# Moving the reload half of the hidden-activation DRAM round trips (h and g) from the SP queue to the GpSimd queue, with the related queue orders adjusted

A Trainium2 kernel in raw Bass, reviewed for correctness before it was run.

## The reference

~~~python
import math
import jax, jax.numpy as jnp
from jax import lax
import numpy as np
D_MODEL = 1024
BATCH = 1
SEQ = 256
DEPTH = 2
MIX_A = 512
SGU_GROUPS = 4
SGU_DG = MIX_A // SGU_GROUPS
CHUNK = 128
N_Q_HEADS = 8
N_KV_HEADS = 2
HEAD_DIM = 64
GQ = N_Q_HEADS // N_KV_HEADS
MIX_B = N_Q_HEADS * HEAD_DIM
MIX_WIDTH = MIX_A + MIX_B
WINDOW = 128
BLOCK = 128
N_BUCKETS = 32
MAX_DISTANCE = 128
D_FF = 2816
IN_COLS = 2 * MIX_A + MIX_B + 2 * N_KV_HEADS * HEAD_DIM
EPS = 1e-6
NEG_INF = -1e30
kernel_name = "hybrid_sgu_swa_macaron_encoder"
def _rmsnorm(x, g):
    x32 = x.astype(jnp.float32)
    inv = lax.rsqrt(jnp.mean(x32 * x32, axis=-1, keepdims=True) + EPS)
    return (x32 * inv).astype(x.dtype) * g
def _swiglu(h, w_in, w_out):
    gu = h @ w_in
    gate, up = jnp.split(gu, 2, axis=-1)
    return (jax.nn.silu(gate) * up) @ w_out
def _t5_bucket(rel):
    nb = N_BUCKETS // 2
    ret = (rel > 0).astype(np.int32) * nb
    n = np.abs(rel)
    max_exact = nb // 2
    large = max_exact + (np.log(np.maximum(n, 1).astype(np.float32) / max_exact)
                         / math.log(MAX_DISTANCE / max_exact) * (nb - max_exact)).astype(np.int32)
    large = np.minimum(large, nb - 1)
    return ret + np.where(n < max_exact, n, large).astype(np.int32)
def _spatial_gating(a_proj, norm_g, w_s, b_s):
    B, S, _ = a_proj.shape
    z = jax.nn.gelu(a_proj)
    u, v = jnp.split(z, 2, axis=-1)
    v = _rmsnorm(v.reshape(B, S, SGU_GROUPS, SGU_DG), norm_g.reshape(SGU_GROUPS, SGU_DG))
    vc = v.reshape(B, S // CHUNK, CHUNK, SGU_GROUPS, SGU_DG)
    s = jnp.einsum('gpq,bcqgd->bcpgd', w_s, vc) + b_s.T[:, :, None]
    return u * s.reshape(B, S, MIX_A)
def _windowed_gqa(q, k, v, q_g, k_g, sink, rel_bias):
    B, S, _ = q.shape
    nB = S // BLOCK
    q = _rmsnorm(q.reshape(B, S, N_Q_HEADS, HEAD_DIM), q_g)
    k = _rmsnorm(k.reshape(B, S, N_KV_HEADS, HEAD_DIM), k_g)
    v = v.reshape(B, S, N_KV_HEADS, HEAD_DIM)
    pad = ((0, 0), (BLOCK, BLOCK), (0, 0), (0, 0))
    kp = jnp.pad(k, pad).reshape(B, nB + 2, BLOCK, N_KV_HEADS, HEAD_DIM)
    vp = jnp.pad(v, pad).reshape(B, nB + 2, BLOCK, N_KV_HEADS, HEAD_DIM)
    kw = jnp.concatenate([kp[:, :-2], kp[:, 1:-1], kp[:, 2:]], axis=2)
    vw = jnp.concatenate([vp[:, :-2], vp[:, 1:-1], vp[:, 2:]], axis=2)
    qb = q.reshape(B, nB, BLOCK, N_KV_HEADS, GQ, HEAD_DIM)
    s = jnp.einsum('bnqhgd,bnkhd->bnhgqk', qb, kw).astype(jnp.float32) * (HEAD_DIM ** -0.5)
    rel = np.arange(3 * BLOCK)[None, :] - BLOCK - np.arange(BLOCK)[:, None]
    bias = rel_bias[_t5_bucket(rel)]
    bias = jnp.transpose(bias, (2, 0, 1)).reshape(N_KV_HEADS, GQ, BLOCK, 3 * BLOCK).astype(jnp.float32)
    key_pos = np.arange(nB)[:, None] * BLOCK + np.arange(3 * BLOCK)[None, :] - BLOCK
    valid = (np.abs(rel) <= WINDOW)[None] & ((key_pos >= 0) & (key_pos < S))[:, None, :]
    s = jnp.where(jnp.asarray(valid)[None, :, None, None], s + bias, NEG_INF)
    sink_l = sink.astype(jnp.float32).reshape(N_KV_HEADS, GQ)[None, None, :, :, None, None]
    m = jnp.maximum(jnp.max(s, axis=-1, keepdims=True), sink_l)
    p = jnp.exp(s - m)
    p = p / (jnp.sum(p, axis=-1, keepdims=True) + jnp.exp(sink_l - m))
    o = jnp.einsum('bnhgqk,bnkhd->bnqhgd', p.astype(vw.dtype), vw)
    return o.reshape(B, S, MIX_B)
def setup_inputs(seed: int = 0) -> dict:
    key = jax.random.key(seed)
    ks = jax.random.split(key, 20)
    f = jnp.float32
    nrm = lambda k, shape, scale: jax.random.normal(k, shape, f) * scale
    gain = lambda k, shape: 1.0 + 0.05 * jax.random.normal(k, shape, f)
    return {
        "x": jax.random.normal(ks[0], (BATCH, SEQ, D_MODEL), f),
        "ffn1_norm": gain(ks[1], (DEPTH, D_MODEL)),
        "ffn1_w_in": nrm(ks[2], (DEPTH, D_MODEL, 2 * D_FF), D_MODEL ** -0.5),
        "ffn1_w_out": nrm(ks[3], (DEPTH, D_FF, D_MODEL), D_FF ** -0.5),
        "mix_norm": gain(ks[4], (DEPTH, D_MODEL)),
        "w_mix_in": nrm(ks[5], (DEPTH, D_MODEL, IN_COLS), D_MODEL ** -0.5),
        "sgu_norm": gain(ks[6], (DEPTH, MIX_A)),
        "sgu_w": nrm(ks[7], (DEPTH, SGU_GROUPS, CHUNK, CHUNK), 0.5 * CHUNK ** -0.5),
        "sgu_b": gain(ks[8], (DEPTH, SGU_GROUPS, CHUNK)),
        "q_norm": gain(ks[9], (DEPTH, HEAD_DIM)),
        "k_norm": gain(ks[10], (DEPTH, HEAD_DIM)),
        "sink": nrm(ks[11], (DEPTH, N_Q_HEADS), 0.5),
        "rel_bias": nrm(ks[12], (N_BUCKETS, N_Q_HEADS), 0.5),
        "w_mix_out": nrm(ks[13], (DEPTH, MIX_WIDTH, D_MODEL), MIX_WIDTH ** -0.5),
        "ffn2_norm": gain(ks[14], (DEPTH, D_MODEL)),
        "ffn2_w_in": nrm(ks[15], (DEPTH, D_MODEL, 2 * D_FF), D_MODEL ** -0.5),
        "ffn2_w_out": nrm(ks[16], (DEPTH, D_FF, D_MODEL), D_FF ** -0.5),
    }
def reference(x, ffn1_norm, ffn1_w_in, ffn1_w_out, mix_norm, w_mix_in, sgu_norm, sgu_w, sgu_b,
              q_norm, k_norm, sink, rel_bias, w_mix_out, ffn2_norm, ffn2_w_in, ffn2_w_out):
    for l in range(DEPTH):
        x = x + 0.5 * _swiglu(_rmsnorm(x, ffn1_norm[l]), ffn1_w_in[l], ffn1_w_out[l])
        h = _rmsnorm(x, mix_norm[l])
        p = h @ w_mix_in[l]
        a_proj = p[..., :2 * MIX_A]
        q = p[..., 2 * MIX_A:2 * MIX_A + MIX_B]
        kv_w = N_KV_HEADS * HEAD_DIM
        k = p[..., 2 * MIX_A + MIX_B:2 * MIX_A + MIX_B + kv_w]
        v = p[..., 2 * MIX_A + MIX_B + kv_w:]
        out_a = _spatial_gating(a_proj, sgu_norm[l], sgu_w[l], sgu_b[l])
        out_b = _windowed_gqa(q, k, v, q_norm[l], k_norm[l], sink[l], rel_bias)
        x = x + jnp.concatenate([out_a, out_b], axis=-1) @ w_mix_out[l]
        x = x + 0.5 * _swiglu(_rmsnorm(x, ffn2_norm[l]), ffn2_w_in[l], ffn2_w_out[l])
    return x
_drawn_inputs = setup_inputs
def setup_inputs(seed=0):
    import zlib
    import numpy as np
    out = dict(_drawn_inputs(seed))
    spreads = {}
    factors = {'sgu_norm': 3.929, 'q_norm': 8.0, 'k_norm': 8.0, 'sink': 8.0}
    for name, (base, spread) in spreads.items():
        noise = np.random.default_rng([zlib.crc32(name.encode()), seed]).standard_normal(out[name].shape)
        drawn = base * np.exp(spread * noise) if base else spread * noise
        out[name] = __import__('jax').numpy.asarray(drawn.astype(out[name].dtype))
    for name, factor in factors.items():
        out[name] = (out[name] * factor).astype(out[name].dtype)
    return out
~~~

## The kernel before

This version passed the check below.

Parts that the change does not touch are left out, as marked.

~~~python
from contextlib import ExitStack
import numpy as np
import concourse.bass as bass
from concourse import mybir
F32 = mybir.dt.float32
F32R = mybir.dt.float32r
BF16 = mybir.dt.bfloat16
ACT = mybir.ActivationFunctionType
ALU = mybir.AluOpType
AX_X = mybir.AxisListType.X
P = 128
EPS = 1e-6
NEG_INF = -1e30
WINDOW = 128
N_BUCKETS = 32
MAX_DISTANCE = 128
SLOTS = 5
RAW = 5
UNIT = 2048
FC = 256
OUT_TILES = (4, 6, 0, 2)
QUADS = (3, 7)
SINGLES = (0, 1, 2, 5, 6, 9, 10)
TERMS = ("B11", "T1", "T2", "T3", "B22", "B21", "T4")
MIX = ("KV", "Q0", "Q1", "V0", "V1", "U0", "U1", "M0", "M1", "M2", "M3")
LAYERS = 2
# ... lines 27 to 55 left out
MADE, USED = whole(stage_made), whole(stage_used)
NTH_MADE = {u: i for i, u in enumerate(MADE)}
NTH_USED = {u: i for i, u in enumerate(USED)}
# ... lines 59 to 62 left out
LAST_READ = {"B11": "T4", "B12": "T3", "B21": "T4", "B22": "B22"}
# ... lines 64 to 76 left out
RAW_SLOT, RAW_BEFORE, RAW_COUNT = places()
RAW_OF = {"B11": "B11", "B21": "B21", "B22": "B22", "T1": "B11", "T2": "B11", "T4": "B11", "T3": "B12"}
HT_SLOT = {0: 0, 1: 1, 2: 0, 5: 1, 3: 0, 4: 1, 6: 0, 9: 1, 7: 0, 8: 1, 10: 0}
HT_BEFORE = {5: 1, 6: 3, 9: 4, 3: 5, 7: 9}
# ... lines 81 to 84 left out
def n_made(u):
    return NTH_MADE[u] + 1
def n_used(u):
    return NTH_USED[u] + 1
def counts(of_stage):
# ... lines 90 to 94 left out
SILU_ORDER = counts(lambda s: both((0, 1, 2, 5, 3, 6, 9, 7, 10)))
H_ORDER = SILU_ORDER
HT_ORDER = H_ORDER
HT_PSUM_ORDER = counts(lambda s: [(c, t) for c in (0, 10) if not by_trip(s, c) for t in range(2)])
TRIP_ORDER = counts(lambda s: [(c,) for c in (0, 1, 2, 5, 3, 6, 9, 7) if by_trip(s, c)])
TRIP_B_ORDER = counts(lambda s: [(c,) for c in QUADS])
GU_ORDER = counts(lambda s: [(c,) for c in SINGLES])
ADD_ORDER = counts(lambda s: [(c, n) for c in QUADS for n in ("T1", "T3", "T2", "T4")])
SNAP_ORDER = counts(lambda s: [(c, n) for c in QUADS for n in ("s1", "s2", "s3")])
SUM_ORDER = counts(lambda s: [(c, n) for c in QUADS for n in ("up1", "up0", "gate0")])
# ... lines 105 to 128 left out
FILLS = ["k0", "k1", "q0", "q1", "p0a", "p0b", "p1a", "p1b", "p2a", "p2b", "p3a", "p3b"]
ROW_HALVES = (slice(0, 64), slice(64, 128))
BY_ACT = [n for n in FILLS if not n.endswith("b")]
BY_DVE = [n for n in FILLS if n.endswith("b") or n[0] in "kq"]
PROJ = ["KV", "Q", "V", "U"]
TAKEN = ["KV0", "KV1", "Q0", "Q1", "V0", "V1", "U0", "U1"]
NORMED = ["K0", "K1", "Q0", "Q1", "V0", "V1"]
def encoder(nc, x, ffn1_norm, ffn1_w_in, ffn1_w_out, mix_norm, w_mix_in, sgu_norm, sgu_w, sgu_b,
            q_norm, k_norm, sink, rel_bias, w_mix_out, ffn2_norm, ffn2_w_in, ffn2_w_out, out):
    _, S, D = x.shape
    DEPTH = ffn1_w_in.shape[0]
    DFF = ffn1_w_out.shape[1]
    NCH = DFF // FC
    MIX_A = sgu_norm.shape[1]
    NG = sgu_w.shape[1]
    HD = q_norm.shape[1]
    NH = sink.shape[1]
    KT = D // P
# ... lines 147 to 153 left out
    RELS = 2 * S - 1
    COPIES = 16
    x_rows = nc.dram_tensor("x_rows", (2, P, D // 2), F32, kind="Internal").ap()
    h_rows = nc.dram_tensor("h_rows", (2, P, 2 * FC), F32, kind="Internal").ap()
    g_rows = nc.dram_tensor("g_rows", (P, 2 * FC), F32, kind="Internal").ap()
    a_rows = nc.dram_tensor("a_rows", (DEPTH, 2, P, MIX_A), F32, kind="Internal").ap()
    bias_rows = nc.dram_tensor("bias_rows", (NH, COPIES, RELS), F32, kind="Internal").ap()
    with ExitStack() as ctx:
        def sb(name, shape, dt=F32):
            return ctx.enter_context(nc.sbuf_tensor(name, shape, dt))
        def bank(name):
            return ctx.enter_context(nc.psum_tensor(name, [P, 512], F32))
        def sem(name):
            return ctx.enter_context(nc.semaphore(name))
# ... lines 168 to 207 left out
        NROW = 60
# ... lines 209 to 211 left out
        G_Q, G_K, G_B = 3 * KT, 3 * KT + 1, 3 * KT + 2
# ... lines 213 to 225 left out
        U = [bank("U0"), bank("U1")]
        TR = [bank("TR0"), bank("TR1")]
        BANKS = {0: U, 1: TR, 2: U, 5: U, 6: [U[1], TR[1]], 9: [U[1], TR[1]], 10: [TR[1], U[0]]}
        QUAD_BANKS = {3: (TR[0], U[0], TR[1]), 7: (TR[0], U[1], U[0])}
        acc = [[bank("C0"), bank("C1")], [bank("D0"), bank("D1")]]
        C0, C1 = acc[0]
        PROJ_BANK = {"KV0": U[0], "KV1": U[1], "Q0": C0, "Q1": C1, "V0": U[0], "V1": U[1],
                     "U0": acc[1][0], "U1": U[0]}
        PV, SG = acc[1][1], U[1]
        HT = {0: [C1, acc[1][1]], 10: [TR[0], U[1]]}
# ... lines 236 to 318 left out
        def slot_before(u):
            i = NTH_MADE[u] - SLOTS
            return None if i < 0 else n_used(MADE[i])
        def n_tran(L, q, t, half):
            return L * 12 + (4 * q + 2 * t + half + 1)
# ... lines 324 to 328 left out
        def n_x_new(L, ph, t, half):
            return L * 12 + (4 * (ph + 1) + 2 * t + half + 1)
        def n_h_rest(n):
            s, c = next(k for k, v in TRIP_ORDER.items() if v == n)
            return HT_ORDER[s, c, 1]
        def n_inv(L, q, t):
# ... lines 335 to 339 left out
        def _(sp):
            def free(load):
                if RAW_BEFORE[load] is not None:
                    sp.wait_ge(lo_ready, n_made(freed_by(RAW_BEFORE[load])))
                return raw[:, RAW_SLOT[load], :]
            def load(u, parts):
                dst = free(u)
                for d, src in parts(dst):
                    sp.dma_start(d, src).then_inc(unit_loaded[RAW_SLOT[u]], 16)
            def load_in(s, c, u):
                def parts(dst):
                    d = dst.rearrange("p (k g n) -> p k g n", k=4, g=2)
                    for g in range(2):
                        yield d[:, :, g, :], w_in[s % 2][s // 2, :, 4 * u:4 * u + 4, g * DFF + c * FC:g * DFF + (c + 1) * FC]
                load((s, "in", c, u), parts)
            def load_block(s, c, name):
                def parts(dst):
                    d = dst.rearrange("p (k n) -> p k n", k=4)
                    k0, col = 4 * (name[1] == "2"), DFF * (name[2] == "2") + c * FC
                    for i in range(2):
                        yield d[:, 2 * i:2 * i + 2, :], w_in[s % 2][s // 2, :, k0 + 2 * i:k0 + 2 * i + 2, col:col + 2 * FC]
                load((s, "sum", c, name), parts)
            def load_first(L, u, parts=(0, 1)):
                unit = (2 * L, "in", 0, u)
# ... lines 364 to 366 left out
                for part in parts:
                    done, ks = (first_loaded[u], unit_loaded[RAW_SLOT[unit]])[part], slice(2 * part, 2 * part + 2)
                    for g in range(2):
                        sp.dma_start(d[:, ks, g, :], w_in[0][L, :, 4 * u + 2 * part:4 * u + 2 * part + 2,
                                                             g * DFF:g * DFF + FC]).then_inc(done, 16)
            def load_out(s, c):
                def parts(dst):
# ... lines 374 to 387 left out
                        yield dst[:, kk * D:(kk + 1) * D], mix_out[L, :, OUT_TILES[i] + kk, :]
                load((2 * L, "mix", f"M{i}"), parts)
            def store_a(L, t):
                sp.wait_ge(a_turned, L * 2 + (t + 1))
                sp.dma_start(a_rows[L, t], qs[:, t, :]).then_inc(a_stored, 16)
            def load_a(L, t):
                sp.wait_ge(a_stored, L * 32 + 16 * (t + 1))
                for j in range(4):
                    src = bass.AP(a_rows.tensor, (2 * L + t) * P * MIX_A + j * P,
                                  [[MIX_A, 32], [32 * MIX_A, 4], [1, P]])
                    sp.dma_start(gv[32 * j:32 * j + 32, t, :].rearrange("p (i n) -> p i n", i=4), src
                                 ).then_inc(a_loaded[t], 16)
            def store_h(s, c):
                n = TRIP_ORDER[s, c]
                sp.wait_ge(h_turned, n)
                if n > 2:
                    sp.wait_ge(h_loaded, 64 * (n - 2))
                sp.dma_start(h_rows[n % 2], h_turns).then_inc(h_stored, 16)
            def load_h(s, c):
                n = TRIP_ORDER[s, c]
                sp.wait_ge(h_stored, 16 * n)
                if n > 1:
                    sp.wait_ge(hT_lo_done, n_h_rest(n - 1))
                for g in range(4):
                    src = bass.AP(h_rows.tensor, TRIP_ORDER[s, c] % 2 * P * 2 * FC + g * P, [[2 * FC, 32], [32 * 2 * FC, 4], [1, P]])
                    sp.dma_start(h_cols[32 * g:32 * g + 32, :].rearrange("p (i n) -> p i n", i=4), src
                                 ).then_inc(h_loaded, 16)
            def store_g(s, c):
                n = TRIP_B_ORDER[s, c]
                sp.wait_ge(g_turned, n)
                if n > 1:
                    sp.wait_ge(g_loaded, 64 * (n - 1))
                sp.dma_start(g_rows, g_turns).then_inc(g_stored, 16)
            def load_g(s, c):
                sp.wait_ge(g_stored, 16 * TRIP_B_ORDER[s, c])
                for g in range(4):
                    src = bass.AP(g_rows.tensor, g * P, [[2 * FC, 32], [32 * 2 * FC, 4], [1, P]])
                    sp.dma_start(g_cols[32 * g:32 * g + 32, :].rearrange("p (i n) -> p i n", i=4), src
                                 ).then_inc(g_loaded, 16)
            def trip_of_x(n):
                for half in range(2):
                    sp.wait_ge(x_turned, 2 * n + half + 1)
                    sp.dma_start(x_rows[half], x_turns[:, half, :]).then_inc(x_stored[half], 16)
                for half in range(2):
                    sp.wait_ge(x_stored[half], 16 * (n + 1))
                    for g in range(4):
                        src = bass.AP(x_rows.tensor, half * P * 512 + g * P, [[512, 32], [32 * 512, 4], [1, P]])
                        sp.dma_start(xgs[1][32 * g:32 * g + 32, half, :].rearrange("p (i n) -> p i n", i=4), src
                                     ).then_inc(x_back[half], 16)
            def ffn_weights(s, after):
                def inner(c):
                    load_in(s, c, 0)
                    load_in(s, c, 1)
                if s == 0:
                    inner(1)
                    load_out(s, 0)
                    inner(2)
                    load_block(s, 3, "B11")
                    load_out(s, 1)
                    load_block(s, 3, "B12")
                    load_in(s, 5, 0)
                    store_h(s, 1)
                    load_h(s, 1)
                    load_block(s, 3, "B22")
                    load_out(s, 2)
                    load_in(s, 5, 1)
                    store_h(s, 2)
                    load_h(s, 2)
                else:
                    inner(1)
                    load_out(s, 0)
                    trip_of_x(s - 1)
                    load_in(s, 2, 0)
                    load_in(s, 2, 1)
                    load_block(s, 3, "B11")
                    store_h(s, 0)
                    load_out(s, 1)
                    load_h(s, 0)
                    load_block(s, 3, "B12")
                    store_h(s, 1)
                    load_in(s, 5, 0)
                    load_h(s, 1)
                    load_block(s, 3, "B22")
                    load_out(s, 2)
                    load_in(s, 5, 1)
                    store_h(s, 2)
                    load_h(s, 2)
                load_block(s, 3, "B21")
                load_in(s, 6, 0)
                load_in(s, 6, 1)
                load_out(s, 5)
                load_block(s, 7, "B11")
                load_out(s, 3)
                store_h(s, 5)
                load_block(s, 7, "B12")
                load_h(s, 5)
                store_g(s, 3)
                load_out(s, 4)
                store_h(s, 3)
                load_g(s, 3)
                load_block(s, 7, "B22")
                load_h(s, 3)
                load_in(s, 9, 0)
                store_h(s, 6)
                load_out(s, 6)
                load_in(s, 9, 1)
                load_block(s, 7, "B21")
                load_h(s, 6)
                load_in(s, 10, 0)
                load_out(s, 9)
                load_in(s, 10, 1)
                load_out(s, 7)
                load_out(s, 8)
                store_h(s, 9)
                load_out(s, 10)
                load_h(s, 9)
                store_g(s, 7)
                store_h(s, 7)
                load_g(s, 7)
                load_h(s, 7)
                if after is not None:
                    after()
            sp.dma_start(xs[:, 0, :], x_tiles[0]).then_inc(x_loaded[0], 16)
            load_first(0, 0)
            load_first(0, 1, (0,))
            sp.dma_start(xs[:, 1, :], x_tiles[1]).then_inc(x_loaded[1], 16)
            load_first(0, 1, (1,))
            for L in range(DEPTH):
                ffn_weights(2 * L, lambda: load_mix(L, "KV", 3 * MIX_A, 4 * HD, 0))
                for name, col in (("Q", 2 * MIX_A), ("V", MIX_A), ("U", 0)):
                    for u in range(2):
                        load_mix(L, f"{name}{u}", col, MIX_A, 4 * u)
                for i in range(3):
                    load_mix_out(L, i)
                store_a(L, 0)
                load_mix_out(L, 3)
                load_a(L, 0)
                store_a(L, 1)
# ... lines 526 to 531 left out
            for t, half in ((0, 0), (0, 1), (1, 0)):
                sp.wait_ge(x_new, n_x_new(DEPTH - 1, 2, t, half))
                cols = slice(half * 512, (half + 1) * 512)
                sp.dma_start(out_tiles[t][:, cols], xs[:, t, cols]).then_inc(stored, 16)
            sp.wait_ge(x_new, n_x_new(DEPTH - 1, 2, 1, 1))
            sp.dma_start(out_tiles[1][:, 512:768], xs[:, 1, 512:768]).then_inc(stored, 16)
            sp.wait_ge(stored, 80)
        @block.gpsimd
        def _(pool):
            steps = 0
            def step(ins):
                nonlocal steps
                steps += 1
                ins.then_inc(pool_step, 1)
                pool.wait_ge(pool_step, steps)
            pool.memset(sq[:, 0:P], 0.0).then_inc(warm_ready, 1)
            step(pool.memset(ident[:, :], 0.0))
            step(pool.affine_select(out=ident[:, :], in_=ident[:, :], compare_op=ALU.not_equal, fill=1.0,
                                    base=0, pattern=[[-1, P]], channel_multiplier=1))
            pool.memset(mhalf[:, :], -0.5).then_inc(consts_ready, 1)
            def rsqrt(L, dst, src, tmp, n, width):
                pool.sem_inc(turns_pool, 1)
                step(pool.tensor_scalar(tmp, src, 1.0 / n, EPS, ALU.mult, ALU.add))
                return pool.tensor_tensor(dst, tmp, mhalf[:, 0:width], ALU.pow)
            def inverse_rms(L, q, t):
                pool.wait_ge(ms_done, n_inv(L, q, t))
                rsqrt(L, inv[:, t:t + 1], ms[:, t:t + 1], mean[:, 30 + t:31 + t], D, 1).then_inc(inv_done, 1)
            def norm(L, name, c0, groups, n):
                pool.wait_ge(sums_done, n_of(L, NORMED, name))
                rsqrt(L, rstd[:, c0:c0 + groups], sums[:, c0:c0 + groups], mean[:, c0:c0 + groups], n,
                      groups).then_inc(rstd_done, 1)
            inverse_rms(0, 0, 0)
            with nc.allow_non_contiguous_dma(reason="256 numbers, once"):
                pool.dma_start(rb[:, :], rel_bias.rearrange("b h -> h b")).then_inc(rb_loaded, 16)
            for r0, v in ((16, mix_norm), (32, ffn2_norm)):
                pool.dma_start(rows[r0:r0 + 2 * KT, :], v.rearrange("l (k p) -> (l k) p", p=P)).then_inc(rows_loaded, 16)
            for r0, v in ((48, q_norm), (50, k_norm)):
                pool.dma_start(rows[r0:r0 + 2, :].rearrange("l (a d) -> l a d", a=2),
                               v.unsqueeze(1).to_broadcast([DEPTH, 2, HD])).then_inc(head_rows_loaded, 16)
            pool.dma_start(rows[52:60, :], sgu_b.rearrange("l g p -> (l g) p")).then_inc(head_rows_loaded, 16)
            step(pool.memset(brow, NEG_INF))
            inverse_rms(0, 0, 1)
            pool.wait_ge(rb_loaded, 16)
            zero = WINDOW + P - 1
            for a, z, b in runs_of_buckets():
                last = pool.tensor_copy(brow[:, zero + a:zero + z], rb[:, b:b + 1].to_broadcast([NH, z - a]))
            step(last)
            pool.wait_ge(units_used, n_used((0, "out", 1)))
            pool.dma_start(bias_rows, brow.unsqueeze(1).to_broadcast([NH, COPIES, RELS])).then_inc(bias_stored, 16)
            for L in range(DEPTH):
                s = 2 * L
                if L == 0:
                    pool.wait_ge(bias_stored, 16)
                for j, u in enumerate([(s, "sum", 3, "B11"), (s, "sum", 3, "T2"), (s, "in", 5, 0), (s, "in", 6, 0)]):
                    pool.wait_ge(units_used, n_used(u))
                    pool.dma_start(ws[32 * j:32 * j + 32, :, :].rearrange("a g (i b) -> a (g i) b", b=32),
                                   sgu_w[L].rearrange("g (i a) q -> a (g i) q", a=32)[:, :, 32 * j:32 * j + 32]
                                   ).then_inc(mix_params, 16)
                pool.dma_start(sgain[:, :], sgu_norm[bass.ds(L, 1), :].partition_broadcast(P)[:, 0, :]).then_inc(mix_params, 16)
                pool.dma_start(sinks[:, :], sink[bass.ds(L, 1), :].partition_broadcast(P)[:, 0, :]).then_inc(mix_params, 16)
                for i, u in enumerate([(s, "sum", 7, "B22"), (s, "sum", 7, "B21"), (s, "sum", 7, "T4"), (s, "in", 10, 0),
                                       (s, "in", 10, 1), (s, "out", 9), (s, "out", 7), (s, "out", 8)]):
                    pool.wait_ge(units_used, n_used(u))
                    src = bass.AP(bias_rows.tensor, P - 1 - COPIES * i, [[RELS - 1, COPIES], [COPIES * RELS, NH], [1, 3 * P]])
                    pool.dma_start(bias[COPIES * i:COPIES * (i + 1), :, :], src).then_inc(bias_loaded, 16)
                inverse_rms(L, 1, 0)
                inverse_rms(L, 1, 1)
                for t in range(2):
                    norm(L, f"K{t}", 2 * t, 2, HD)
                for t in range(2):
                    norm(L, f"Q{t}", 4 + 8 * t, NH, HD)
                for t in range(2):
                    norm(L, f"V{t}", 20 + 4 * t, NG, P)
                inverse_rms(L, 2, 0)
                inverse_rms(L, 2, 1)
                if L < DEPTH - 1:
                    inverse_rms(L, 3, 0)
                    inverse_rms(L, 3, 1)
        @block.scalar
        def _(act):
            def hi_of(u, cols=slice(0, UNIT)):
                if slot_before(u) is not None:
                    act.wait_ge(units_used, slot_before(u))
                return act.activation(w_hi[:, slot_of(u), cols], raw[:, raw_of(u), cols], ACT.Copy)
            def split(u):
                r, n = landed(u)
                act.wait_ge(unit_loaded[r], n)
                hi_of(u).then_inc(hi_ready, 1)
            def split_term(s, c, name):
                u = (s, "sum", c, name)
                if name[0] == "B":
                    split(u)
                    return
                act.wait_ge(terms_added, ADD_ORDER[s, c, name])
# ... lines 626 to 635 left out
            def silu(s, c, t):
                if t == 0:
                    act.wait_ge(gu_ready, GU_ORDER[s, c])
                else:
                    act.wait_ge(units_used, n_used((s, "in", c, 1)))
                if c == 0:
                    act.wait_ge(inv_done, n_inv(s // 2, 2 * (s % 2), t))
                if c == 1:
                    act.wait_ge(h_done, H_ORDER[s, 0, t])
                if c in (6, 10) and t == 0:
                    act.wait_ge(h_done, H_ORDER[s, c - 3, 1])
                act.activation(gate[:, t, :], BANKS[c][t][:, 0:FC], ACT.Silu, scale=inv[:, t:t + 1]).then_inc(silu_done, 1)
            def silu_pair(s, c, t):
                if t == 0:
                    act.wait_ge(sums_added, SUM_ORDER[s, c, "gate0"])
                    act.activation(s1, s1, ACT.Silu, scale=inv[:, 0:1]).then_inc(silu_done, 1)
                else:
                    act.wait_ge(units_used, n_used((s, "sum", c, "T4")))
                    act.wait_ge(h_done, H_ORDER[s, c + 2, 1])
                    act.activation(gate_pair, QUAD_BANKS[c][0][:, :], ACT.Silu, scale=inv[:, 1:2]).then_inc(silu_done, 1)
            def copy_sum(s, c, name):
                to, after = {"s1": (s1, "B11"), "s2": (s2, "T2"), "s3": (s3, "T3")}[name]
                act.wait_ge(units_used, n_used((s, "sum", c, after)))
                act.activation(to, QUAD_BANKS[c][0][:, :], ACT.Copy).then_inc(sums_copied, 1)
            def x_hi(s):
                for j, x_ in enumerate((x5, x7, x6, x3)):
                    act.wait_ge(x_combined, 4 * s + j + 1)
                    act.activation(xc[:, 0, j, :], x_, ACT.Copy).then_inc(xc_hi_done, 1)
            def take_hT(s, c, t):
                act.wait_ge(hT_psum, HT_PSUM_ORDER[s, c, t])
                if c == 10:
                    act.wait_ge(units_used, n_used((s, "out", 7)))
                act.activation(hT_hi[:, 0, :, t * P:(t + 1) * P],
                               HT[c][t][:, 0:FC].rearrange("p (k n) -> p k n", k=2), ACT.Copy).then_inc(hT_hi_done, 1)
            def round_h(s, c):
                act.wait_ge(h_loaded, 64 * TRIP_ORDER[s, c])
                if c in HT_BEFORE:
                    act.wait_ge(units_used, n_used((s, "out", HT_BEFORE[c])))
                for kk in range(2):
                    act.activation(h_as_tokens(hT_hi[:, HT_SLOT[c], kk, :]), h_as_loaded(h_cols, kk), ACT.Copy
                                   ).then_inc(hT_hi_done, 1)
            def round_pair(s, c, t):
                if t == 0:
                    act.wait_ge(units_used, n_used((s, "out", HT_BEFORE[c])))
                    act.wait_ge(g_loaded, 64 * TRIP_B_ORDER[s, c])
                else:
                    act.wait_ge(h_loaded, 64 * TRIP_ORDER[s, c])
                act.activation(pair_as_tokens(hT_hi, t), pair_as_loaded(h_cols if t == 1 else g_cols), ACT.Copy
                               ).then_inc(hT_hi_done, 1)
            def sum_squares(L, ph, t):
# ... lines 686 to 703 left out
            def ffn(L, f, after):
# ... lines 705 to 712 left out
                if s == 0:
# ... lines 714 to 730 left out
                    silu(s, 2, 0)
                    round_h(s, 1)
                    silu(s, 2, 1)
                    copy_sum(s, 3, "s1")
                else:
# ... lines 736 to 744 left out
                    made(2, 0)
                    x_hi(s)
                    silu(s, 0, 1)
                    silu(s, 1, 0)
                    made(2, 1)
                    term(3, "B11")
                    silu(s, 1, 1)
                    round_h(s, 0)
                    out(1)
                    silu(s, 2, 0)
                    made(5, 0)
                    term(3, "T1")
                    round_h(s, 1)
                    silu(s, 2, 1)
                    copy_sum(s, 3, "s1")
                term(3, "T2")
                out(2)
                term(3, "T3")
                made(5, 1)
                round_h(s, 2)
                copy_sum(s, 3, "s2")
                term(3, "B22")
                term(3, "B21")
                term(3, "T4")
                made(6, 0)
                copy_sum(s, 3, "s3")
                silu(s, 5, 0)
                made(6, 1)
                silu(s, 5, 1)
                out(5)
                term(7, "B11")
                silu_pair(s, 3, 0)
                silu_pair(s, 3, 1)
                round_h(s, 5)
                out(3)
                term(7, "T1")
                out(4)
                silu(s, 6, 0)
# ... lines 783 to 791 left out
                made(9, 1)
                round_h(s, 6)
                term(7, "B22")
                term(7, "B21")
                term(7, "T4")
                made(10, 0)
                copy_sum(s, 7, "s3")
# ... lines 799 to 805 left out
                silu_pair(s, 7, 1)
                round_h(s, 9)
                out(10)
                round_pair(s, 7, 0)
# ... lines 810 to 837 left out
            def take(L, name, dst, func, width):
# ... lines 839 to 841 left out
                else:
                    last = {"KV": "KV", "Q": "Q1", "V": "V1", "U": "U1"}[name[:-1]]
                    act.wait_ge(units_used, n_used((2 * L, "mix", last)))
                if name[:-1] == "KV":
                    act.wait_ge(inv_done, n_inv(L, 1, t))
# ... lines 847 to 859 left out
            def evacuate(L, name, dst, width=512, scale=1.0):
# ... lines 861 to 863 left out
                if len(dst.shape) == 3:
                    src = src.rearrange("p (k n) -> p k n", k=dst.shape[1])
                act.activation(dst, src, ACT.Copy, scale=scale).then_inc(tr_act, 1)
            def take_o(L, t):
                act.wait_ge(pv_ready, L * 4 + (2 * t + 2))
# ... lines 869 to 940 left out
        def _(dve):
# ... lines 942 to 969 left out
            def multiply(s, c, t):
                dve.wait_ge(silu_done, SILU_ORDER[s, c, t])
                if c in (6, 10) and t == 0:
                    dve.wait_ge(h_turned, TRIP_ORDER[s, c - 3])
                up, silu_ = BANKS[c][t][:, FC:2 * FC], gate[:, t, :]
                if not by_trip(s, c):
# ... lines 976 to 985 left out
            def add_gate(s, c):
                dve.wait_ge(sums_copied, SNAP_ORDER[s, c, "s1"])
                dve.wait_ge(units_used, n_used((s, "sum", c, "B21")))
                dve.tensor_tensor(s1, s1, QUAD_BANKS[c][1][:, :], ALU.add).then_inc(sums_added, 1)
            def add_up(s, c, t):
                to, name, after = (s2, "s2", "B22") if t == 0 else (s3, "s3", "T3")
                dve.wait_ge(sums_copied, SNAP_ORDER[s, c, name])
                dve.wait_ge(units_used, n_used((s, "sum", c, after)))
                dve.tensor_tensor(to, to, QUAD_BANKS[c][2][:, :], ALU.add).then_inc(sums_added, 1)
            def multiply_pair(s, c, t):
                dve.wait_ge(sums_added, SUM_ORDER[s, c, f"up{t}"])
                dve.wait_ge(silu_done, SILU_ORDER[s, c, t])
                if t == 0:
                    dve.wait_ge(h_turned, TRIP_ORDER[s, c + 2])
                else:
                    dve.wait_ge(g_turned, TRIP_B_ORDER[s, c])
                up, silu_ = (s2, s1) if t == 0 else (s3, gate_pair)
                for k in range(4):
# ... lines 1004 to 1009 left out
            def turn_h(s, c):
                dve.wait_ge(h_done, H_ORDER[s, c, 1])
                if TRIP_ORDER[s, c] > 1:
                    dve.wait_ge(h_stored, 16 * (TRIP_ORDER[s, c] - 1))
                dve.transpose(h_turns, h_blocks).then_inc(h_turned, 1)
            def turn_g(s, c):
                dve.wait_ge(h_done, H_ORDER[s, c, 0])
                if TRIP_B_ORDER[s, c] > 1:
                    dve.wait_ge(g_stored, 16 * (TRIP_B_ORDER[s, c] - 1))
                dve.transpose(g_turns, h_blocks).then_inc(g_turned, 1)
            def rest_h(s, c):
                for kk in range(2):
                    dve.wait_ge(hT_hi_done, HT_ORDER[s, c, kk])
                    dve.tensor_tensor(h_as_tokens(hT_lo[:, HT_SLOT[c], kk, :]), h_as_loaded(h_cols, kk),
                                      h_as_tokens(hT_hi[:, HT_SLOT[c], kk, :]).bitcast(F32), ALU.subtract).then_inc(hT_lo_done, 1)
            def rest_pair(s, c, t):
                dve.wait_ge(hT_hi_done, HT_ORDER[s, c, t])
                dve.tensor_tensor(pair_as_tokens(hT_lo, t), pair_as_loaded(h_cols if t == 1 else g_cols),
                                  pair_as_tokens(hT_hi, t).bitcast(F32), ALU.subtract).then_inc(hT_lo_done, 1)
            def combine_x(s):
                def block(t, half):
# ... lines 1031 to 1046 left out
            def take_hT(s, c, t):
                dve.wait_ge(hT_hi_done, HT_ORDER[s, c, t])
                cols = slice(t * P, (t + 1) * P)
                dve.tensor_tensor(hT_lo[:, 0, :, cols], HT[c][t][:, 0:FC].rearrange("p (k n) -> p k n", k=2),
                                  hT_hi[:, 0, :, cols].bitcast(F32), ALU.subtract).then_inc(hT_lo_done, 1)
            def residual(L, ph, t):
                if t == 0:
                    dve.wait_ge(acc_ready, L * 3 + (ph + 1))
                elif ph == 1:
                    dve.wait_ge(units_used, n_used((2 * L, "mix", "M3")))
                else:
                    if ph == 2 and L == DEPTH - 1:
                        dve.wait_ge(units_used, n_used((2 * L + 1, "out", 8)))
                        xq = xs[:, 1, 768:1024]
                        dve.scalar_tensor_tensor(out=xq, in0=acc[1][1][:, 256:512], scalar=inv[:, 1:2], in1=xq,
# ... lines 1062 to 1064 left out
                for half in range(2):
                    if t == 1 and half == 1 and ph == 2 and L == DEPTH - 1:
                        for q in range(2):
                            if q == 0:
                                dve.wait_ge(quarter_sum, 1)
                            else:
                                dve.wait_ge(units_used, n_used((2 * L + 1, "out", 10)))
                            xq = xs[:, 1, 512 + 256 * q:768 + 256 * q]
                            dve.scalar_tensor_tensor(out=xq, in0=(acc[1][1], U[0])[q][:, 0:256],
# ... lines 1074 to 1076 left out
                    if t == 1 and half == 1 and ph != 1:
                        dve.wait_ge(units_used, n_used((2 * L + ph // 2, "out", 10)))
                        dve.sem_inc(turns_dve, 1)
                    xh = xs[:, t, half * 512:(half + 1) * 512]
# ... lines 1081 to 1120 left out
            def ffn(L, f, after):
# ... lines 1122 to 1157 left out
                else:
# ... lines 1159 to 1167 left out
                    made(2, 1)
                    dve.wait_ge(h_turned, TRIP_ORDER[s, 0])
                    multiply(s, 1, 0)
                    term(3, "B11")
# ... lines 1172 to 1430 left out
        def _(pe):
# ... lines 1432 to 1440 left out
            def project(unit, t, u, dst, width):
# ... lines 1442 to 1453 left out
                if t == 1:
                    last.then_inc(units_used, 1)
                return last
            def sum_out(unit, t, lhs_hi, lhs_lo, start, stop, used):
# ... lines 1458 to 1462 left out
                if used:
                    last.then_inc(units_used, 1)
                return last
            def term_product(s, c, name, bank_):
# ... lines 1467 to 1469 left out
                for k in range(4):
# ... lines 1471 to 1476 left out
                    last = products([bank_], x_hi, x_lo, slot_of(u), [slice(k * 512, (k + 1) * 512)],
                                    k == 0 and not opened, k == 3, opened)
                last.then_inc(units_used, 1)
            def transpose_x(L, q, t):
                for half in range(2):
# ... lines 1482 to 1485 left out
            def enter_first():
# ... lines 1487 to 1525 left out
                for u in range(2):
# ... lines 1527 to 1530 left out
                    pe.wait_ge(xT_lo_done, n_tran(0, 0, 1, u))
                    low_high(1, ks, True).then_inc(units_used, 1)
                    if u == 0:
                        pe.wait_ge(hi_ready, n_made((0, "in", 0, 1)))
# ... lines 1535 to 1538 left out
            def last_columns():
                slot = slot_of((2 * DEPTH - 1, "out", 10))
                for q, to in enumerate((acc[1][1][:, 0:256], U[0][:, 0:256])):
                    if q == 0:
                        pe.wait_ge(part_added, 1)
                    for kk in range(2):
# ... lines 1545 to 1548 left out
                        last = pe.matmul(to, h_lo, w_hi[:, slot, c], start=False, stop=kk == 1, skip_group_check=q == 0)
                    last.then_inc(quarter_sum if q == 0 else units_used, 1)
            def ffn(L, f):
                s = 2 * L + f
# ... lines 1553 to 1564 left out
                def leave(c, t, last_of_all=False):
                    if quad_of(c):
                        pe.wait_ge(hT_lo_done, HT_ORDER[s, quad_of(c), t])
                    else:
                        pe.wait_ge(hT_lo_done, HT_ORDER[s, c, 1 if by_trip(s, c) else t])
                    cols, i = slice(t * P, (t + 1) * P), HT_SLOT[c]
                    last = sum_out((s, "out", c), t, lambda kk: hT_hi[:, i, kk, cols], lambda kk: hT_lo[:, i, kk, cols],
# ... lines 1572 to 1667 left out
                pe.wait_ge(x_new, n_x_new(L, 2 * f, 0, 1))
                pe.wait_ge(hT_lo_done, HT_ORDER[s, 10, 1])
                if f == 1:
                    if L < DEPTH - 1:
# ... lines 1672 to 1676 left out
                for n in range(2):
# ... lines 1678 to 1680 left out
                    for kk in range(2):
                        last = products([acc[1][n][:, :]], hT_hi[:, 0, kk, P:2 * P], hT_lo[:, 0, kk, P:2 * P],
                                        slot_of(final), [slice(kk * D + n * 512, kk * D + (n + 1) * 512)],
                                        False, kk == 1, f == 1 and L == DEPTH - 1)
                    last.then_inc(half_sum if n == 0 else units_used, 1)
            def fill(L, name, blocks):
                n = FILLS.index(name)
# ... lines 1688 to 1836 left out
_INS = ["x", "ffn1_norm", "ffn1_w_in", "ffn1_w_out", "mix_norm", "w_mix_in", "sgu_norm", "sgu_w", "sgu_b",
        "q_norm", "k_norm", "sink", "rel_bias", "w_mix_out", "ffn2_norm", "ffn2_w_in", "ffn2_w_out"]
def kernel(**inputs):
# ... lines 1840 to 1845 left out
    for name in _INS:
        a = _np.ascontiguousarray(inputs[name])
        arrays[f"in_{name}_dram"] = a
        args.append(nc.dram_tensor(f"in_{name}_dram", a.shape, _mybir.dt.from_np(a.dtype), kind="ExternalInput").ap())
    args.append(nc.dram_tensor("out_0_dram", arrays["in_x_dram"].shape, _mybir.dt.float32, kind="ExternalOutput").ap())
# ... lines 1851 to 1854 left out
~~~

## The change

The FFN turns its hidden activations by a DVE transpose, a store to DRAM and a rearranged reload. Both halves were issued by SP, so a reload waiting for its store held up the weight loads queued behind it. The change leaves `store_h` and `store_g` on SP and issues `load_h` and `load_g` from GpSimd, with the same waits and semaphores. The bias-table and SGU parameter transfers on GpSimd are placed around the reloads, `B12` is fetched before `out 1` in the later stages, and ScalarE rounds chunk 2 before it makes unit `(5, 1)`.

~~~diff
--- before.py
+++ after.py
@@ -402,29 +402,14 @@
                 sp.wait_ge(h_turned, n)
                 if n > 2:
                     sp.wait_ge(h_loaded, 64 * (n - 2))
                 sp.dma_start(h_rows[n % 2], h_turns).then_inc(h_stored, 16)
-            def load_h(s, c):
-                n = TRIP_ORDER[s, c]
-                sp.wait_ge(h_stored, 16 * n)
-                if n > 1:
-                    sp.wait_ge(hT_lo_done, n_h_rest(n - 1))
-                for g in range(4):
-                    src = bass.AP(h_rows.tensor, TRIP_ORDER[s, c] % 2 * P * 2 * FC + g * P, [[2 * FC, 32], [32 * 2 * FC, 4], [1, P]])
-                    sp.dma_start(h_cols[32 * g:32 * g + 32, :].rearrange("p (i n) -> p i n", i=4), src
-                                 ).then_inc(h_loaded, 16)
             def store_g(s, c):
                 n = TRIP_B_ORDER[s, c]
                 sp.wait_ge(g_turned, n)
                 if n > 1:
                     sp.wait_ge(g_loaded, 64 * (n - 1))
                 sp.dma_start(g_rows, g_turns).then_inc(g_stored, 16)
-            def load_g(s, c):
-                sp.wait_ge(g_stored, 16 * TRIP_B_ORDER[s, c])
-                for g in range(4):
-                    src = bass.AP(g_rows.tensor, g * P, [[2 * FC, 32], [32 * 2 * FC, 4], [1, P]])
-                    sp.dma_start(g_cols[32 * g:32 * g + 32, :].rearrange("p (i n) -> p i n", i=4), src
-                                 ).then_inc(g_loaded, 16)
             def trip_of_x(n):
                 for half in range(2):
                     sp.wait_ge(x_turned, 2 * n + half + 1)
                     sp.dma_start(x_rows[half], x_turns[:, half, :]).then_inc(x_stored[half], 16)
@@ -446,66 +431,54 @@
                     load_out(s, 1)
                     load_block(s, 3, "B12")
                     load_in(s, 5, 0)
                     store_h(s, 1)
-                    load_h(s, 1)
                     load_block(s, 3, "B22")
                     load_out(s, 2)
                     load_in(s, 5, 1)
                     store_h(s, 2)
-                    load_h(s, 2)
                 else:
                     inner(1)
                     load_out(s, 0)
                     trip_of_x(s - 1)
                     load_in(s, 2, 0)
                     load_in(s, 2, 1)
                     load_block(s, 3, "B11")
                     store_h(s, 0)
+                    load_block(s, 3, "B12")
                     load_out(s, 1)
-                    load_h(s, 0)
-                    load_block(s, 3, "B12")
                     store_h(s, 1)
                     load_in(s, 5, 0)
-                    load_h(s, 1)
                     load_block(s, 3, "B22")
                     load_out(s, 2)
                     load_in(s, 5, 1)
                     store_h(s, 2)
-                    load_h(s, 2)
                 load_block(s, 3, "B21")
                 load_in(s, 6, 0)
                 load_in(s, 6, 1)
                 load_out(s, 5)
                 load_block(s, 7, "B11")
                 load_out(s, 3)
                 store_h(s, 5)
                 load_block(s, 7, "B12")
-                load_h(s, 5)
                 store_g(s, 3)
                 load_out(s, 4)
                 store_h(s, 3)
-                load_g(s, 3)
                 load_block(s, 7, "B22")
-                load_h(s, 3)
                 load_in(s, 9, 0)
                 store_h(s, 6)
                 load_out(s, 6)
                 load_in(s, 9, 1)
                 load_block(s, 7, "B21")
-                load_h(s, 6)
                 load_in(s, 10, 0)
                 load_out(s, 9)
                 load_in(s, 10, 1)
                 load_out(s, 7)
                 load_out(s, 8)
                 store_h(s, 9)
                 load_out(s, 10)
-                load_h(s, 9)
                 store_g(s, 7)
                 store_h(s, 7)
-                load_g(s, 7)
-                load_h(s, 7)
                 if after is not None:
                     after()
             sp.dma_start(xs[:, 0, :], x_tiles[0]).then_inc(x_loaded[0], 16)
             load_first(0, 0)
@@ -559,8 +532,23 @@
             def norm(L, name, c0, groups, n):
                 pool.wait_ge(sums_done, n_of(L, NORMED, name))
                 rsqrt(L, rstd[:, c0:c0 + groups], sums[:, c0:c0 + groups], mean[:, c0:c0 + groups], n,
                       groups).then_inc(rstd_done, 1)
+            def load_h(s, c):
+                n = TRIP_ORDER[s, c]
+                pool.wait_ge(h_stored, 16 * n)
+                if n > 1:
+                    pool.wait_ge(hT_lo_done, n_h_rest(n - 1))
+                for g in range(4):
+                    src = bass.AP(h_rows.tensor, TRIP_ORDER[s, c] % 2 * P * 2 * FC + g * P, [[2 * FC, 32], [32 * 2 * FC, 4], [1, P]])
+                    pool.dma_start(h_cols[32 * g:32 * g + 32, :].rearrange("p (i n) -> p i n", i=4), src
+                                 ).then_inc(h_loaded, 16)
+            def load_g(s, c):
+                pool.wait_ge(g_stored, 16 * TRIP_B_ORDER[s, c])
+                for g in range(4):
+                    src = bass.AP(g_rows.tensor, g * P, [[2 * FC, 32], [32 * 2 * FC, 4], [1, P]])
+                    pool.dma_start(g_cols[32 * g:32 * g + 32, :].rearrange("p (i n) -> p i n", i=4), src
+                                 ).then_inc(g_loaded, 16)
             inverse_rms(0, 0, 0)
             with nc.allow_non_contiguous_dma(reason="256 numbers, once"):
                 pool.dma_start(rb[:, :], rel_bias.rearrange("b h -> h b")).then_inc(rb_loaded, 16)
             for r0, v in ((16, mix_norm), (32, ffn2_norm)):
@@ -575,23 +563,35 @@
             zero = WINDOW + P - 1
             for a, z, b in runs_of_buckets():
                 last = pool.tensor_copy(brow[:, zero + a:zero + z], rb[:, b:b + 1].to_broadcast([NH, z - a]))
             step(last)
-            pool.wait_ge(units_used, n_used((0, "out", 1)))
+            load_h(0, 1)
+            load_h(0, 2)
+            pool.wait_ge(units_used, n_used((0, "out", 2)))
             pool.dma_start(bias_rows, brow.unsqueeze(1).to_broadcast([NH, COPIES, RELS])).then_inc(bias_stored, 16)
             for L in range(DEPTH):
                 s = 2 * L
                 if L == 0:
                     pool.wait_ge(bias_stored, 16)
+                else:
+                    load_h(s, 0)
+                    load_h(s, 1)
+                    load_h(s, 2)
                 for j, u in enumerate([(s, "sum", 3, "B11"), (s, "sum", 3, "T2"), (s, "in", 5, 0), (s, "in", 6, 0)]):
                     pool.wait_ge(units_used, n_used(u))
                     pool.dma_start(ws[32 * j:32 * j + 32, :, :].rearrange("a g (i b) -> a (g i) b", b=32),
                                    sgu_w[L].rearrange("g (i a) q -> a (g i) q", a=32)[:, :, 32 * j:32 * j + 32]
                                    ).then_inc(mix_params, 16)
                 pool.dma_start(sgain[:, :], sgu_norm[bass.ds(L, 1), :].partition_broadcast(P)[:, 0, :]).then_inc(mix_params, 16)
                 pool.dma_start(sinks[:, :], sink[bass.ds(L, 1), :].partition_broadcast(P)[:, 0, :]).then_inc(mix_params, 16)
-                for i, u in enumerate([(s, "sum", 7, "B22"), (s, "sum", 7, "B21"), (s, "sum", 7, "T4"), (s, "in", 10, 0),
-                                       (s, "in", 10, 1), (s, "out", 9), (s, "out", 7), (s, "out", 8)]):
+                load_h(s, 5)
+                load_g(s, 3)
+                load_h(s, 3)
+                load_h(s, 6)
+                load_h(s, 9)
+                load_g(s, 7)
+                load_h(s, 7)
+                for i, u in enumerate([(s, "out", 9), *[(s, "out", 7)] * 3, *[(s, "out", 8)] * 4]):
                     pool.wait_ge(units_used, n_used(u))
                     src = bass.AP(bias_rows.tensor, P - 1 - COPIES * i, [[RELS - 1, COPIES], [COPIES * RELS, NH], [1, 3 * P]])
                     pool.dma_start(bias[COPIES * i:COPIES * (i + 1), :, :], src).then_inc(bias_loaded, 16)
                 inverse_rms(L, 1, 0)
@@ -603,8 +603,15 @@
                 for t in range(2):
                     norm(L, f"V{t}", 20 + 4 * t, NG, P)
                 inverse_rms(L, 2, 0)
                 inverse_rms(L, 2, 1)
+                for c in (0, 1, 2, 5):
+                    load_h(s + 1, c)
+                load_g(s + 1, 3)
+                for c in (3, 6, 9):
+                    load_h(s + 1, c)
+                load_g(s + 1, 7)
+                load_h(s + 1, 7)
                 if L < DEPTH - 1:
                     inverse_rms(L, 3, 0)
                     inverse_rms(L, 3, 1)
         @block.scalar
@@ -759,10 +766,10 @@
                     copy_sum(s, 3, "s1")
                 term(3, "T2")
                 out(2)
                 term(3, "T3")
+                round_h(s, 2)
                 made(5, 1)
-                round_h(s, 2)
                 copy_sum(s, 3, "s2")
                 term(3, "B22")
                 term(3, "B21")
                 term(3, "T4")
~~~

## The check

The check is the build for the chip, then a run in the instruction-level simulator with its race detector on. The run must end, and the outputs must be finite and agree with the reference within bounds. The ways it can end:

A. it passes
B. a data race: two accesses to the same memory (SBUF, PSUM or DRAM) that nothing orders, a PSUM bank conflict among them
C. a semaphore race: a wait that different increments can meet, or an increment or clear that is not ordered with a wait and can change what the wait sees
D. deadlock or hang: instructions wait on each other for ever, whether the build finds the cycle, the simulator stops, or the run times out
E. NaN or inf turns up in an output or on the way
F. wrong values: finite, but they differ from the reference by more than the check allows
G. a read of memory that was never written or still holds another tile's data, or an access out of bounds
H. the build refuses the kernel: no space, an operand or instruction that the hardware rules do not allow, or a check of the builder such as low-precision accumulation
I. the chip stops the program with an error

## The review, before the run

**h_cols.** GpSimd DMAs write it; ACT `round_h`/`round_pair` and DVE `rest_h`/`rest_pair` read it. The reload keeps `pool.wait_ge(h_stored, 16 * n)` and `pool.wait_ge(hT_lo_done, n_h_rest(n - 1))`. DVE's rest follows ACT's rounding through `hT_hi_done`, so both readers are covered. Load n cannot be issued before load n-1 was consumed, so `h_loaded >= 64 * n` has one meaning.

**h_rows.** It has two halves, `n % 2`. Store n waits `h_loaded >= 64 * (n - 2)`, and load n-2 is the last reader of that half. Stores are serial because `turn_h` waits `h_stored` for n-1. SP may now run ahead by one store, which the two halves allow.

**g_cols, g_rows.** `load_g` has no wait of its own on `hT_lo_done`. On GpSimd, `load_g(s, 7)` follows `load_h(s, 9)`, which waited for the rest of chunk 6; that is later than `(3, 0)` in `HT_ORDER`. `load_g(s, 3)` follows `load_h(s, 5)`, which covers the previous stage's `(7, 0)`. `store_g` still waits `g_loaded`.

**Coverage.** Stage 0 needs 1, 2, 5, g3, 3, 6, 9, g7, 7. The first two precede the layer loop and the rest are inside it. Stage 2 adds chunk 0 in the `else`. Stages 1 and 3 come from the `s + 1` group. The order equals `TRIP_ORDER` everywhere, and no reload is lost or doubled.

**GpSimd order, the main hang risk.**
- `load_h(s, 5)` now sits behind a wait for `(s, "in", 6, 0)`. This hangs if PE runs `out 5` before that unit. ACT makes 6/0 and 6/1 before `out(5)` and `round_h(s, 5)`. The old bias list names, for the second quad, T4, in 10/0, in 10/1, out 9, out 7, out 8. The first quad therefore likely runs in 6/0 ahead of out 5.
- Bias waits are now out 9, out 7 and out 8, each no earlier than before. `inverse_rms(L, 1, ·)` already stood behind out 8.
- `inverse_rms(0, 3, ·)` follows stage 1's reloads but is first needed in stage 2.
- Delaying the `bias_rows` store to out 2 is safe. `bias_stored` is still awaited before the ws and bias transfers.

**SP without its reload waits.** SP lost only `hT_lo_done`, `h_stored` and `g_stored`. Raw slots are guarded by `lo_ready`, `xgs[1]` by `x_turned`, and gv by the a_turned/a_stored chain.

**B12 before out 1.** Each load waits for its own `RAW_BEFORE`. With five slots, B12 should replace out 0 or a chunk 2 unit, both made before out 1. A hang needs B12 to replace out 1 itself or a load that is freed after it. `unit_loaded` is per slot, so swapping loads in different slots keeps the counts.

**round_h(s, 2) before made(5, 1).** Chunk 2 is not in `HT_BEFORE`, so slot 0 relies on earlier ACT waits for out 0. Counting back five in the visible made order, T3's slot wait is for out 1, which is after out 0. The reorder does not drop that protection. `hi_ready` and `hT_hi_done` keep their own orders. It could hang only if DVE did `turn_h(s, 2)` or `rest_h(s, 1)` after the low part of `(5, 1)`. Both belong to work that ACT feeds before T2, so this is unlikely.

**DMA form.** Each reload is 32 partitions by 4 runs of 128 contiguous fp32, with no cast. GpSimd already issues comparable rearranged copies. The Trainium skill's "DMA: Bandwidth & Descriptors" says both generators feed the same 16 engines and that the full increment means landed data, so the waits keep their meaning.

**Numerics.** The arithmetic is the same and the data take the same path.

Least trust: the in-order GpSimd stream between the ws waits and `load_h(s, 5)`, together with the ACT reorder against the unseen DVE order.

A 86%, B 4%, C 2%, D 5%, E 0.5%, F 1%, G 0.5%, H 0.5%, I 0.5%

Forecast: A

## The result

The version passed the check. It also gave the right result on a Trainium2 chip.

## Which parts matter

Each of these was run through the same check:

- the change without its part at lines 406 to 426 (from `def load_h(s, c):`) of the kernel before: passed the check

## Why

The check passed. The reasons below come from the printed lines; where lines are left out, only the pass speaks.

**h_cols.** GpSimd now writes it. The moved `load_h` keeps `pool.wait_ge(h_stored, 16 * n)`, so the stored half is in DRAM. It also keeps `pool.wait_ge(hT_lo_done, n_h_rest(n - 1))`, so DVE has finished the previous chunk. DVE's rest waits for ACT's rounding through `hT_hi_done`, so one wait covers both readers. Dropping it could have let reload n overwrite `h_cols` while chunk n-1 was still read (not run).

**h_rows.** Stores stay on SP and alternate halves by `n % 2`. `sp.wait_ge(h_loaded, 64 * (n - 2))` waits for the last reader of that half. SP used to issue both store and reload in one order; the two halves and this wait now carry the order across queues.

**g_cols.** `load_g` has no wait of its own on `hT_lo_done`. It follows `load_h(s, 5)` or `load_h(s, 9)`. The first waits for the rest of chunk 2, which lies after the previous stage's chunk 7. The second waits for the rest of chunk 6, which lies after `(3, 0)`. GpSimd keeps the SP order here. Issuing `load_g(s, 7)` ahead of the reloads of 6 and 9 would have hung: it waits for chunk 7's store, and ACT makes chunk 7's `B22` after `round_h(s, 6)`, which needs the reload behind that wait (not run).

**GpSimd order.** One queue now holds reloads, parameter transfers and `inverse_rms`. The bias waits are, place by place, no earlier than before: position 0 goes from `B22` to `out 9`, positions 1 to 3 go to `out 7`, positions 4 to 7 to `out 8`. The reloads stand ahead of them. Leaving the old list ahead of `load_h(s, 5)` would have hung. GpSimd would wait there first for `(s, "sum", 7, "B22")`. In the printed ACT order that unit comes after `round_h(s, 5)`, which needs the reload behind the wait (not run).

**ACT order.** `round_h(s, 2)` now precedes `made(5, 1)`. It needs `store_h(s, 2)`, which stands on SP after `load_in(s, 5, 1)`. That load waits for a raw slot. In the old order ACT made `(5, 1)` straight after `T3`, so the slot had to become free from ACT work no later than `T3`. ACT still does that work first. Moving `round_h(s, 2)` ahead of the unit that frees the slot would have closed a cycle (not run).

**hT_hi, slot 0.** Chunk 2 has no `HT_BEFORE` entry. In stages 1 to 3, `T3` is five units after `out 1` in the printed ACT order, so its slot wait already covers `out 0`.

**B12 ahead of out 1.** Each load waits for its own `RAW_BEFORE`, and `unit_loaded` is kept per raw slot.

The run with lines 406 to 426 put back also passed. It restores two SP definitions that nothing calls any more, so it says nothing about the move itself.

The evidence does not settle the DVE order around `turn_h(s, 2)`, `rest_h(s, 1)` and the low half of `(5, 1)`, nor what `places()` assigns. Those lines are left out; the pass shows only that no cycle and no race arose there.

## On a chip

This version also gave the right result on a Trainium2 chip, so nothing about correctness was left open for the run made. The Trainium skill's page "SBUF — State Buffer" says descriptors for DMAs issued from GpSimd can wait while VectorE runs in a 2-port mode, so the time a reload takes may change; no timing is shown.

## The review in hindsight

The forecast was right. The deciding step was to check every moved reload against its own waits (`h_stored`, `hT_lo_done`, `g_stored`) and then to trace the GpSimd queue for a wait standing ahead of a reload that feeds it. The new bias list was found to be no earlier than the old one at any position.

One step reached its conclusion without stating all its grounds. The review said of the ACT reorder that "It could hang only if DVE did `turn_h(s, 2)` or `rest_h(s, 1)` after the low part of `(5, 1)`". It left out SP: `store_h(s, 2)` is issued after `load_in(s, 5, 1)`, so the moved `round_h(s, 2)` also depends on that load's raw slot becoming free. The printed lines close this, because the earlier passing order needed the same slot free before `made(5, 1)`, with ACT work up to `T3` and no further.

The slot-0 argument counted back five units in the stages whose ACT order is printed; for stage 0 that order is partly left out, a limit the review marked only with the words "the visible made order".

## What to carry to other kernels

When DMAs move from one issuing queue to another, list the orders the old queue gave for free and, for each one that accesses to the same memory still need, find what now gives it, such as a semaphore wait at the later DMA of the pair or ahead of it on its queue. A load with no wait for its buffer's earlier readers may depend on the waits of the loads ahead of it, so check whether it does and, if so, that those waits still stand ahead of it on the new queue. Then walk the new queue in order and check that no wait in front of a moved DMA depends on what that DMA feeds; the skill's DMA page says it is the completion semaphore, not the queue, that shows the data landed.
